# A change to a kernel

A Trainium2 kernel in Tile. Each change is traced through the code before it is run; then its result is given, and at the end why.

## The inputs

From the reference program:

~~~python
D_MODEL = 1024
BATCH = 1
SEQ = 512
DEPTH = 2
N_MIXERS = 2
N_HEADS = 4
QK_DIM = D_MODEL // (2 * N_HEADS)
V_DIM = D_MODEL // N_HEADS
CHUNK = 128
GATE_CAP = 15.0
CONV_WIDTH = 3
D_FF = 4 * D_MODEL
EPS = 1e-6
N_MLSTM_LAYERS = (DEPTH + 1) // 2
N_CONV_LAYERS = DEPTH // 2
QK_COLS = N_HEADS * QK_DIM
MLSTM_IN = 2 * QK_COLS + 2 * D_MODEL + 2 * N_HEADS
CONV_IN = 3 * D_MODEL
kernel_name = "hybrid_mlstm_shortconv_sqrelu"
_drawn_inputs = setup_inputs
def setup_inputs(seed: int = 0) -> dict:
    key = jax.random.key(seed)
    ks = jax.random.split(key, 12)
    f32 = jnp.float32
    x = jax.random.normal(ks[0], (BATCH, SEQ, D_MODEL), f32)
    norm_g = 1.0 + 0.05 * jax.random.normal(ks[1], (DEPTH, 4, D_MODEL), f32)
    w_in_mlstm = jax.random.normal(ks[2], (N_MLSTM_LAYERS, D_MODEL, MLSTM_IN), f32) * D_MODEL ** -0.5
    i_bias = -3.0 + 0.1 * jax.random.normal(ks[3], (N_MLSTM_LAYERS, N_HEADS), f32)
    f_bias = (jnp.linspace(3.0, 6.0, N_HEADS, dtype=f32)[None, :]
              + 0.1 * jax.random.normal(ks[4], (N_MLSTM_LAYERS, N_HEADS), f32))
    b_gates_mlstm = jnp.concatenate([i_bias, f_bias], axis=-1)
    g_hnorm = 1.0 + 0.05 * jax.random.normal(ks[5], (N_MLSTM_LAYERS, D_MODEL), f32)
    w_out_mlstm = jax.random.normal(ks[6], (N_MLSTM_LAYERS, D_MODEL, D_MODEL), f32) * D_MODEL ** -0.5
    w_in_conv = jax.random.normal(ks[7], (N_CONV_LAYERS, D_MODEL, CONV_IN), f32) * D_MODEL ** -0.5
    w_conv = jax.random.normal(ks[8], (N_CONV_LAYERS, CONV_WIDTH, D_MODEL), f32) * CONV_WIDTH ** -0.5
    w_out_conv = jax.random.normal(ks[9], (N_CONV_LAYERS, D_MODEL, D_MODEL), f32) * D_MODEL ** -0.5
    w_mlp_up = jax.random.normal(ks[10], (DEPTH, D_MODEL, D_FF), f32) * D_MODEL ** -0.5
    w_mlp_down = jax.random.normal(ks[11], (DEPTH, D_FF, D_MODEL), f32) * D_FF ** -0.5
    return {"x": x, "norm_g": norm_g, "w_in_mlstm": w_in_mlstm, "b_gates_mlstm": b_gates_mlstm,
            "g_hnorm": g_hnorm, "w_out_mlstm": w_out_mlstm, "w_in_conv": w_in_conv,
            "w_conv": w_conv, "w_out_conv": w_out_conv, "w_mlp_up": w_mlp_up,
            "w_mlp_down": w_mlp_down}
def setup_inputs(seed=0):
    import zlib
    import numpy as np
    out = dict(_drawn_inputs(seed))
    spreads = {}
    factors = {}
    for name, (base, spread) in spreads.items():
        noise = np.random.default_rng([zlib.crc32(name.encode()), seed]).standard_normal(out[name].shape)
        drawn = base * np.exp(spread * noise) if base else spread * noise
        out[name] = __import__('jax').numpy.asarray(drawn.astype(out[name].dtype))
    for name, factor in factors.items():
        out[name] = (out[name] * factor).astype(out[name].dtype)
    return out
~~~

## The kernel

This version passes the check below.

~~~python
from contextlib import ExitStack
import concourse.bass as bass
import concourse.tile as tile
from concourse import mybir
from concourse.masks import make_identity
from concourse._compat import with_exitstack
F32 = mybir.dt.float32
F32R = mybir.dt.float32r
BF16 = mybir.dt.bfloat16
AF = mybir.ActivationFunctionType
ALU = mybir.AluOpType
P = 128
D = 1024
S = 512
NT = S // P
KO = D // P
H = 4
DK = 128
DV = 256
VA = DV + 1
QK = H * DK
FF = 4 * D
G = 4
CAP = 15.0
EPS = 1e-6
PB = 4
STEPS = ((0, 2), (2, 4))
NW = 8
NT2 = 7
@with_exitstack
def tile_hybrid_trunk(
    ctx: ExitStack,
    tc: tile.TileContext,
    x: bass.AP,
    norm_g: bass.AP,
    w_in_mlstm: bass.AP,
    b_gates: bass.AP,
    g_hnorm: bass.AP,
    w_out_mlstm: bass.AP,
    w_in_conv: bass.AP,
    w_conv: bass.AP,
    w_out_conv: bass.AP,
    w_up: bass.AP,
    w_dn: bass.AP,
    out: bass.AP,
):
    nc = tc.nc
    x2, out2 = x[0], out[0]
    const = ctx.enter_context(tc.tile_pool(name="const", bufs=1))
    big = ctx.enter_context(tc.tile_pool(name="big", bufs=1))
    ps = ctx.enter_context(tc.tile_pool(name="ps", bufs=1, space=bass.MemoryType.PSUM))
    def psum(tag, bufs):
        return ps.tile([P, 512], F32, tag=tag, name=tag, bufs=bufs)
    def pu():
        return psum("pu", 4)
    def pd():
        return psum("pd", 2)
    def pt():
        return psum("pt", 2)
    def half_kb(dtype=F32, n=512):
        return big.tile([P, n], dtype, tag="t2", name="t2", bufs=NT2)
    def split(dst_hi, dst_lo, src):
        nc.scalar.copy(dst_hi, src)
        nc.vector.tensor_tensor(out=dst_lo, in0=src, in1=dst_hi.bitcast(F32), op=ALU.subtract)
    def piece(src, a):
        raw = big.tile([P, 1024], F32, tag="raw", name="raw", bufs=3)
        nc.sync.dma_start(raw.rearrange("p (a b) -> p a b", a=a), src)
        w = big.tile([P, 2, 1024], F32R, tag="w", name="w", bufs=NW)
        split(w[:, 0, :], w[:, 1, :], raw)
        return w.rearrange("p s (a b) -> p s a b", a=a)
    def cols_piece(wm, c0):
        return piece(wm[:, c0 : c0 + P].rearrange("(ko p) m -> p ko m", p=P), KO)
    def mm3(o, lhs, rhs, first, last):
        lh, ll = lhs
        rh, rl = rhs
        nc.tensor.matmul(o, lh, rh, start=first, stop=False)
        nc.tensor.matmul(o, lh, rl, start=False, stop=False)
        nc.tensor.matmul(o, ll, rh, start=False, stop=last)
    def proj_T(o, w, xT, t0, t1):
        for ko in range(KO):
            mm3(
                o[:, t0 * P : t1 * P],
                (w[:, 0, ko, :], w[:, 1, ko, :]),
                (xT[0][:, t0:t1, ko, :], xT[1][:, t0:t1, ko, :]),
                ko == 0,
                ko == KO - 1,
            )
    def proj_T_many(sources, xT, then):
        n = min(PB, len(sources))
        ws = [cols_piece(*src) for src in sources[:n]]
        os = [pu() for _ in range(n)]
        for t0, t1 in STEPS:
            for i in range(n):
                proj_T(os[i], ws[i], xT, t0, t1)
                if t1 == NT:
                    then(i, os[i])
        for i in range(n, len(sources)):
            w = cols_piece(*sources[i])
            o = pu()
            proj_T(o, w, xT, 0, NT)
            then(i, o)
    ident = const.tile([P, P], F32, name="ident")
    make_identity(nc, ident)
    identb = const.tile([P, P], BF16, name="identb")
    make_identity(nc, identb)
    mhalf = const.tile([P, 2], F32, name="mhalf")
    nc.vector.memset(mhalf, -0.5)
    def gain(i, k):
        g = const.tile([P, D], F32, tag="gain", name="gain", bufs=2)
        nc.sync.dma_start(g, norm_g[i, k].partition_broadcast(P))
        return g
    def small(n=1):
        return const.tile([P, n], F32, tag="small", name="small", bufs=16)
    def rstd_of(ms2):
        r = small()
        nc.vector.scalar_tensor_tensor(
            out=r, in0=ms2[:, 0:1], scalar=EPS, in1=ms2[:, 1:2], op0=ALU.add, op1=ALU.add
        )
        nc.gpsimd.tensor_tensor(out=r, in0=r, in1=mhalf[:, 0:1], op=ALU.pow)
        return r
    def junk(n):
        return big.tile([P, n], BF16, tag="junk", name="junk", bufs=1)
    def half_ms(src, ms2, hf):
        nc.scalar.activation(
            junk(512), src, AF.Square, scale=float(D) ** -0.5, accum_out=ms2[:, hf : hf + 1]
        )
    def x_tile():
        return big.tile([P, H * VA], F32, tag="xr", name="xr", bufs=4)
    def acc_tile():
        return big.tile([P, H * VA], F32, tag="acc", name="acc", bufs=4)
    def new_xT():
        return [
            big.tile([P, NT, KO, P], F32R, tag=f"xT{s}", name=f"xT{s}", bufs=1) for s in range(2)
        ]
    def halves(n=2):
        return [slice(i * D // n, (i + 1) * D // n) for i in range(n)]
    def pre_norm(t, xt, g, xT):
        ms = small(2)
        for hf, hs in enumerate(halves()):
            half_ms(xt[:, hs], ms, hf)
        r = rstd_of(ms)
        for q, hs in enumerate(halves()):
            xn = half_kb()
            nc.vector.scalar_tensor_tensor(
                out=xn, in0=xt[:, hs], scalar=r, in1=g[:, hs], op0=ALU.mult, op1=ALU.mult
            )
            tp = pt()
            for k in range(4):
                nc.tensor.transpose(tp[:, k * P : (k + 1) * P], xn[:, k * P : (k + 1) * P], ident)
            hi = xT[0][:, t, 4 * q : 4 * q + 4, :].rearrange("p k n -> p (k n)")
            lo = xT[1][:, t, 4 * q : 4 * q + 4, :].rearrange("p k n -> p (k n)")
            split(hi, lo, tp)
    def add_normed(yg, ms2, xt, store):
        r = rstd_of(ms2)
        for hs in halves():
            nc.vector.scalar_tensor_tensor(
                out=xt[:, hs], in0=yg[:, hs], scalar=r, in1=xt[:, hs], op0=ALU.mult, op1=ALU.add
            )
            if store is not None:
                nc.sync.dma_start(store[:, hs], xt[:, hs])
    def hb():
        return big.tile([P, 2, S], F32R, tag="hb", name="hb", bufs=8)
    def scratch(a, b):
        return big.tile([P, a, b], F32, tag="w", name="scratch", bufs=NW)
    def out_proj(wm, hT, g, tail):
        ws = {}
        ygs, mss = [None] * NT, [None] * NT
        def ks(o, t, hf, k0, k1):
            for k in range(k0, k1):
                w = ws[hf][k // 2]
                mm3(
                    o,
                    (hT[k][:, 0, t * P : (t + 1) * P], hT[k][:, 1, t * P : (t + 1) * P]),
                    (w[:, 0, k % 2, :], w[:, 1, k % 2, :]),
                    k == 0,
                    k == KO - 1,
                )
        def done(o, t, hf):
            hs = halves()[hf]
            if hf == 0:
                ygs[t] = acc_tile()
                mss[t] = small(2)
            half_ms(o, mss[t], hf)
            nc.vector.tensor_tensor(out=ygs[t][:, hs], in0=o, in1=g[:, hs], op=ALU.mult)
            if hf == 1:
                tail(t, ygs[t], mss[t])
        for tp, hf in ((0, 0), (0, 1), (1, 0), (1, 1)):
            if tp == 0:
                ws[hf] = [
                    piece(
                        wm[2 * i * P : 2 * (i + 1) * P, halves()[hf]].rearrange(
                            "(k p) m -> p k m", p=P
                        ),
                        2,
                    )
                    for i in range(4)
                ]
            ts = (2 * tp, 2 * tp + 1)
            os = [pd() for _ in ts]
            if (tp, hf) == (0, 0):
                for o, t in zip(os, ts):
                    ks(o, t, hf, 0, KO - 2)
                for o, t in zip(os, ts):
                    ks(o, t, hf, KO - 2, KO)
                    done(o, t, hf)
            else:
                for o, t in zip(os, ts):
                    ks(o, t, hf, 0, KO)
                    done(o, t, hf)
    xT = new_xT()
    g0 = gain(0, 0)
    for t in range(NT):
        xt = x_tile()
        nc.sync.dma_start(xt[:, :D], x2[t * P : (t + 1) * P, :])
        pre_norm(t, xt, g0, xT)
    wi = w_in_mlstm[0]
    vrow = half_kb(n=P)[0:32, :]
    nc.sync.dma_start(vrow[0:24, :], w_conv[0].rearrange("k (j p) -> (k j) p", p=P))
    nc.sync.dma_start(vrow[24:32, :], g_hnorm[0].rearrange("(j p) -> j p", p=P))
    vps = pt()
    nc.tensor.transpose(vps[:, 0:32], vrow, ident[0:32, 0:32])
    vcol = const.tile([P, 32], F32, name="vcol")
    nc.vector.tensor_copy(vcol, vps[:, 0:32])
    graw = big.tile([P, KO, 2 * H], F32, tag="raw", name="graw", bufs=3)
    nc.sync.dma_start(
        graw, wi[:, 2 * QK + 2 * D : 2 * QK + 2 * D + 2 * H].rearrange("(ko p) m -> p ko m", p=P)
    )
    gw = big.tile([P, KO, P], F32R, tag="hb", name="gw", bufs=8)
    nc.gpsimd.memset(gw.bitcast(F32), 0.0)
    for e in range(2):
        split(
            gw[:, :, 32 * e : 32 * e + H],
            gw[:, :, 64 + 32 * e : 64 + 32 * e + H],
            graw[:, :, e * H : (e + 1) * H],
        )
    bg = const.tile([P, 1], F32, name="bg")
    nc.gpsimd.memset(bg, 0.0)
    bcol = b_gates[0].rearrange("(n one) -> n one", one=1)
    nc.sync.dma_start(bg[0:H, :], bcol[0:H])
    nc.sync.dma_start(bg[32 : 32 + H, :], bcol[H : 2 * H])
    bgc = const.tile([P, 1], F32, name="bgc")
    nc.vector.tensor_scalar(out=bgc, in0=bg, scalar1=1.0 / CAP, scalar2=None, op0=ALU.mult)
    qT = [None] * H
    kT = [None] * H
    qk = [None] * H
    gp = pd()
    for t0, t1 in STEPS:
        for ko in range(KO):
            for part in range(2):
                nc.tensor.matmul(
                    gp[:, t0 * P : t1 * P],
                    gw[:, ko, :],
                    xT[part][:, t0:t1, ko, :],
                    start=ko == 0 and part == 0,
                    stop=ko == KO - 1 and part == 1,
                )
    def take_qk(i, o):
        h = i // 2
        if i % 2 == 0:
            qk[h] = big.tile([P, 2, S], F32, tag="hb", name="qk", bufs=8)
            nc.scalar.mul(qk[h][:, 1, :], o, float(DK) ** -0.5)
            kT[h] = qk[h][:, 1, :]
        else:
            nc.vector.tensor_copy(qk[h][:, 0, :], o)
            qT[h] = qk[h][:, 0, :]
    proj_T_many(
        [(wi, (QK if i % 2 == 0 else 0) + (i // 2) * DK) for i in range(2 * H)], xT, take_qk
    )
    row_tiles = [scratch(4, S) for _ in range(2)]
    row_i = [0]
    def rows():
        i = row_i[0]
        row_i[0] += 1
        return row_tiles[i // 4][0:H, i % 4, :]
    GR = 32 + H
    glow, th = half_kb()[0:GR, :], half_kb()[0:GR, :]
    nc.vector.tensor_copy(glow, gp[64 : 64 + GR, :])
    nc.vector.tensor_tensor(out=glow, in0=gp[0:GR, :], in1=glow, op=ALU.add)
    nc.scalar.activation(th, glow, AF.Tanh, bias=bgc[0:GR], scale=1.0 / CAP)
    thi, thf = th[0:H, :], th[32:GR, :]
    e, u, lnu, nb = rows(), rows(), rows(), rows()
    nc.scalar.activation(e, thf, AF.Exp, scale=-CAP)
    nc.vector.tensor_scalar(out=u, in0=e, scalar1=1.0, scalar2=None, op0=ALU.add)
    nc.scalar.activation(lnu, u, AF.Ln)
    nc.vector.tensor_scalar(out=u, in0=u, scalar1=1.0, scalar2=None, op0=ALU.subtract)
    nc.vector.reciprocal(u, u)
    nc.vector.tensor_tensor(out=e, in0=e, in1=u, op=ALU.mult)
    nc.vector.tensor_tensor(out=lnu, in0=lnu, in1=e, op=ALU.mult)
    reset = rows()
    nc.gpsimd.memset(reset, 1.0)
    nc.gpsimd.memset(reset.rearrange("h (c l) -> h c l", l=P)[:, :, 0:1], 0.0)
    nc.vector.tensor_tensor_scan(nb, reset, lnu, 0.0, op0=ALU.mult, op1=ALU.add)
    T1 = half_kb()
    nc.gpsimd.memset(T1, 0.0)
    a = T1[0:H, :]
    nc.vector.scalar_tensor_tensor(
        out=a, in0=thi, scalar=CAP, in1=nb, op0=ALU.mult, op1=ALU.add
    )
    M = rows()
    mprev = const.tile([H, NT + 1], F32, name="mprev")
    nc.gpsimd.memset(mprev, 0.0)
    for c in range(NT):
        cs = slice(c * P, (c + 1) * P)
        nc.vector.tensor_tensor_scan(
            M[:, cs], a[:, cs], a[:, cs], mprev[:, c : c + 1], op0=ALU.max, op1=ALU.max
        )
        last = slice((c + 1) * P - 1, (c + 1) * P)
        nc.vector.tensor_tensor(
            out=mprev[:, c + 1 : c + 2], in0=M[:, last], in1=nb[:, last], op=ALU.subtract
        )
    def by_chunk(r):
        return r.rearrange("h (c l) -> h c l", l=P)
    M3 = by_chunk(M)
    nc.vector.tensor_tensor(
        out=by_chunk(T1[32 : 32 + H, :]),
        in0=mprev[:, 0:NT].unsqueeze(2).broadcast_to([H, NT, P]),
        in1=M3,
        op=ALU.subtract,
    )
    nc.vector.tensor_tensor(out=T1[64 : 64 + H, :], in0=nb, in1=M, op=ALU.subtract)
    nc.vector.tensor_tensor(
        out=by_chunk(T1[96 : 96 + H, :]),
        in0=by_chunk(a),
        in1=M3[:, :, P - 1 : P].broadcast_to([H, NT, P]),
        op=ALU.subtract,
    )
    cps = pt()
    for c in range(NT):
        nc.tensor.transpose(cps[:, c * P : (c + 1) * P], T1[:, c * P : (c + 1) * P], ident)
    cp4 = cps.rearrange("p (c q m) -> p c q m", c=NT, q=4)
    acol = const.tile([P, NT, H], F32, name="acol")
    nc.scalar.copy(acol, cp4[:, :, 0, 0:H])
    ecol = const.tile([P, NT, 3, H], F32, name="ecol")
    nc.scalar.activation(ecol, cp4[:, :, 1:4, 0:H], AF.Exp)
    lastp = half_kb(n=P)
    nc.gpsimd.tensor_copy(lastp, ident[:, P - 1 : P].to_broadcast([P, P]))
    dps = pt()
    nc.tensor.matmul(dps[:, 0 : NT * H], lastp, ecol[:, :, 0, :], start=True, stop=True)
    dec = const.tile([P, NT, H], F32, name="dec")
    nc.vector.tensor_copy(dec.rearrange("p c h -> p (c h)"), dps[:, 0 : NT * H])
    M2 = big.tile([P, S], F32R, tag="t2", name="M2", bufs=NT2)[0:GR, :]
    nc.gpsimd.memset(M2.bitcast(F32), 0.0)
    split(M2[0:H, :], M2[32:GR, :], M)
    sel = big.tile([P, H, P], F32R, tag="t2", name="sel", bufs=NT2)[0:GR, :, :]
    nc.gpsimd.memset(sel.bitcast(F32), 0.0)
    for h in range(H):
        for p0 in (0, 32):
            nc.vector.tensor_copy(
                sel[p0 : p0 + H, h, :],
                ident[p0 : p0 + H, p0 + h : p0 + h + 1].to_broadcast([H, P]),
            )
    DT = scratch(4, S).rearrange("p h (c l) -> p h c l", c=NT)
    for h in range(H):
        mb = pt()
        nc.tensor.matmul(mb, sel[:, h, :], M2, start=True, stop=True)
        for c in range(NT):
            nc.scalar.activation(
                DT[:, h, c, :],
                mb[:, c * P : (c + 1) * P],
                AF.Exp,
                bias=acol[:, c, h : h + 1],
                scale=-1.0,
            )
        nc.gpsimd.affine_select(
            out=DT[:, h, :, :],
            in_=DT[:, h, :, :],
            compare_op=ALU.is_ge,
            fill=0.0,
            base=0,
            pattern=[[0, NT], [1, P]],
            channel_multiplier=-1,
        )
    v = [x_tile().rearrange("p (h e) -> p h e", h=H) for _ in range(NT)]
    for t in range(NT):
        nc.gpsimd.memset(v[t][:, :, DV : DV + 1], 1.0)
    def v_half(hf, then):
        c0 = 2 * QK + hf * 512
        ws = [
            piece(
                wi[2 * i * P : 2 * (i + 1) * P, c0 : c0 + 512].rearrange("(k p) m -> p k m", p=P),
                2,
            )
            for i in range(4)
        ]
        for t in range(NT):
            o = pu()
            for ko in range(KO):
                mm3(
                    o,
                    (xT[0][:, t, ko, :], xT[1][:, t, ko, :]),
                    (ws[ko // 2][:, 0, ko % 2, :], ws[ko // 2][:, 1, ko % 2, :]),
                    ko == 0,
                    ko == KO - 1,
                )
            nc.scalar.copy(
                v[t][:, 2 * hf : 2 * hf + 2, 0:DV], o.rearrange("p (h e) -> p h e", h=2)
            )
            then(t)
    comb = [None] * NT
    Pm = scratch(NT, S)
    kw = scratch(NT, S)
    C = [None] * H
    Cs = [big.tile([P, H, VA], F32, tag="hb", name="C", bufs=8) for _ in range(2)]
    def scores(c):
        cs = slice(c * P, (c + 1) * P)
        sp = pd()
        for h in range(H):
            nc.tensor.matmul(
                sp[:, h * P : (h + 1) * P], kT[h][:, cs], qT[h][:, cs], start=True, stop=True
            )
        nc.vector.tensor_tensor(
            out=Pm[:, c, :].rearrange("p (h l) -> p h l", h=H),
            in0=sp.rearrange("p (h l) -> p h l", h=H),
            in1=DT[:, :, c, :],
            op=ALU.mult,
        )
        if c < NT - 1:
            kp = pd()
            for h in range(H):
                nc.tensor.transpose(kp[:, h * P : (h + 1) * P], kT[h][:, cs], ident)
            nc.vector.tensor_tensor(
                out=kw[:, c, :].rearrange("p (h l) -> p h l", h=H),
                in0=kp.rearrange("p (h l) -> p h l", h=H),
                in1=ecol[:, c, 2, :].unsqueeze(2).broadcast_to([P, H, P]),
                op=ALU.mult,
            )
    def core(c, hf):
        cs = slice(c * P, (c + 1) * P)
        if hf == 0:
            comb[c] = acc_tile().rearrange("p (h e) -> p h e", h=H)
        for h in range(2 * hf, 2 * hf + 2):
            ip = pt()
            nc.tensor.matmul(
                ip[:, 0:VA], Pm[:, c, h * P : (h + 1) * P], v[c][:, h, :], start=True, stop=True
            )
            if c == 0:
                nc.scalar.copy(comb[c][:, h, :], ip[:, 0:VA])
            else:
                ep = pd()
                nc.tensor.matmul(ep[:, 0:VA], qT[h][:, cs], C[h], start=True, stop=True)
                nc.scalar.mul(comb[c][:, h, :], ep[:, 0:VA], ecol[:, c, 0, h : h + 1])
                nc.vector.tensor_tensor(
                    out=comb[c][:, h, :], in0=comb[c][:, h, :], in1=ip[:, 0:VA], op=ALU.add
                )
            if c < NT - 1:
                vp = pd()
                nc.tensor.matmul(
                    vp[:, 0:VA], kw[:, c, h * P : (h + 1) * P], v[c][:, h, :], start=True, stop=True
                )
                Cn = Cs[c % 2][:, h, :]
                if c == 0:
                    nc.vector.tensor_copy(Cn, vp[:, 0:VA])
                else:
                    nc.vector.scalar_tensor_tensor(
                        out=Cn,
                        in0=C[h],
                        scalar=dec[:, c, h : h + 1],
                        in1=vp[:, 0:VA],
                        op0=ALU.mult,
                        op1=ALU.add,
                    )
                C[h] = Cn
        hs = slice(2 * hf, 2 * hf + 2)
        r = small(2)
        den = comb[c][:, hs, DV:VA].rearrange("p h one -> p (h one)")
        nc.vector.scalar_tensor_tensor(
            out=r, in0=den, scalar=-1.0, in1=ecol[:, c, 1, hs], op0=ALU.mult, op1=ALU.max
        )
        nc.vector.tensor_tensor(out=r, in0=r, in1=den, op=ALU.max)
        nc.vector.reciprocal(r, r)
        ms = small(2)
        for i in range(2):
            nc.scalar.activation(
                junk(DV), comb[c][:, 2 * hf + i, 0:DV], AF.Square, scale=float(DV) ** -0.5,
                accum_out=ms[:, i : i + 1],
            )
        f = small(2)
        nc.vector.tensor_tensor(out=f, in0=r, in1=r, op=ALU.mult)
        nc.vector.tensor_tensor(out=f, in0=f, in1=ms, op=ALU.mult)
        nc.vector.tensor_scalar(out=f, in0=f, scalar1=EPS, scalar2=None, op0=ALU.add)
        nc.gpsimd.tensor_tensor(out=f, in0=f, in1=mhalf, op=ALU.pow)
        nc.vector.tensor_tensor(out=f, in0=f, in1=r, op=ALU.mult)
        for i in range(2):
            hh = comb[c][:, 2 * hf + i, 0:DV]
            nc.vector.tensor_scalar(
                out=hh, in0=hh, scalar1=f[:, i : i + 1], scalar2=None, op0=ALU.mult
            )
    hT = [None] * KO
    def take_o(j, o):
        sg = half_kb()
        nc.scalar.activation(sg, o, AF.Sigmoid)
        h, e0 = j // 2, (j % 2) * P
        tp = pt()
        for c in range(NT):
            nc.tensor.transpose(tp[:, c * P : (c + 1) * P], comb[c][:, h, e0 : e0 + P], ident)
        pr = half_kb()
        nc.vector.scalar_tensor_tensor(
            out=pr, in0=tp, scalar=vcol[:, 24 + j : 25 + j], in1=sg, op0=ALU.mult, op1=ALU.mult
        )
        hT[j] = hb()
        split(hT[j][:, 0, :], hT[j][:, 1, :], pr)
    v_half(0, scores)
    v_half(1, lambda c: core(c, 0))
    for j in range(KO):
        w = cols_piece(wi, 2 * QK + D + j * P)
        o = pu()
        proj_T(o, w, xT, 0, 4)
        if j < NT:
            core(j, 1)
        take_o(j, o)
    xs = [None] * NT
    def tail_to(gn, nxt):
        def tail(t, yg, ms2):
            if nxt is None:
                add_normed(yg, ms2, xs[t], out2[t * P : (t + 1) * P, :])
            else:
                add_normed(yg, ms2, xs[t], None)
                pre_norm(t, xs[t], gn, nxt)
        return tail
    for t in range(NT):
        xs[t] = x_tile()
        nc.sync.dma_start(xs[t][:, :D], x2[t * P : (t + 1) * P, :])
    xT2 = new_xT()
    out_proj(w_out_mlstm[0], hT, gain(0, 1), tail_to(gain(0, 2), xT2))
    def mlp(i, xT, gy, tail):
        hs = {}
        def take(j, o):
            r = half_kb()
            nc.scalar.activation(r, o, AF.Relu)
            q = half_kb()
            nc.vector.scalar_tensor_tensor(
                out=q, in0=o, scalar=0.0, in1=r, op0=ALU.max, op1=ALU.mult
            )
            hs[j] = hb()
            split(hs[j][:, 0, :], hs[j][:, 1, :], q)
        def up(g):
            if g == 0:
                proj_T_many([(w_up[i], j * P) for j in range(G)], xT, take)
            else:
                for j in range(g * G, (g + 1) * G):
                    w = cols_piece(w_up[i], j * P)
                    o = pu()
                    proj_T(o, w, xT, 0, 4)
                    take(j, o)
        NG = FF // P // G
        ys = [None] * NT
        mss = [None] * NT
        def down(g):
            ws = [
                piece(w_dn[i][j * P : (j + 1) * P, :].rearrange("p (a m) -> p a m", a=1), 1)
                for j in range(g * G, (g + 1) * G)
            ]
            for t in range(NT):
                if g == 0:
                    ys[t] = acc_tile()
                    mss[t] = small(2)
                for hf in range(2):
                    o = pd()
                    for k in range(G):
                        hk = hs[g * G + k]
                        mm3(
                            o,
                            (hk[:, 0, t * P : (t + 1) * P], hk[:, 1, t * P : (t + 1) * P]),
                            (
                                ws[k][:, 0, 0, hf * 512 : (hf + 1) * 512],
                                ws[k][:, 1, 0, hf * 512 : (hf + 1) * 512],
                            ),
                            k == 0,
                            k == G - 1,
                        )
                    yh = ys[t][:, hf * 512 : (hf + 1) * 512]
                    if g == 0:
                        nc.scalar.copy(yh, o)
                    else:
                        nc.vector.tensor_tensor(out=yh, in0=yh, in1=o, op=ALU.add)
                    if g == NG - 1:
                        half_ms(yh, mss[t], hf)
                        nc.gpsimd.tensor_tensor(
                            out=yh, in0=yh, in1=gy[:, hf * 512 : (hf + 1) * 512], op=ALU.mult
                        )
                if g == NG - 1:
                    tail(t, ys[t], mss[t])
        up(0)
        for g in range(NG):
            if g + 1 < NG:
                up(g + 1)
            down(g)
    xT3 = new_xT()
    mlp(0, xT2, gain(0, 3), tail_to(gain(1, 0), xT3))
    us = {}
    yT = [None] * KO
    def take_c(i, o):
        j, what = i // 3, i % 3
        if what == 0:
            us["c"] = half_kb()
            nc.scalar.copy(us["c"], o)
        elif what == 1:
            u = big.tile([P, S + 2], F32, tag="u", name="u", bufs=1)
            nc.gpsimd.memset(u[:, 0:2], 0.0)
            nc.vector.tensor_tensor(out=u[:, 2:], in0=o, in1=us["c"], op=ALU.mult)
            y = half_kb()
            nc.vector.tensor_scalar(
                out=y, in0=u[:, 0:S], scalar1=vcol[:, j : j + 1], scalar2=None, op0=ALU.mult
            )
            for k in range(1, 3):
                nc.vector.scalar_tensor_tensor(
                    out=y,
                    in0=u[:, k : k + S],
                    scalar=vcol[:, 8 * k + j : 8 * k + j + 1],
                    in1=y,
                    op0=ALU.mult,
                    op1=ALU.add,
                )
            us["y"] = y
        else:
            q = half_kb()
            nc.vector.tensor_tensor(out=q, in0=o, in1=us["y"], op=ALU.mult)
            yT[j] = hb()
            split(yT[j][:, 0, :], yT[j][:, 1, :], q)
    seg = (D, 2 * D, 0)
    proj_T_many(
        [(w_in_conv[0], seg[i % 3] + (i // 3) * P) for i in range(3 * KO)], xT3, take_c
    )
    xT4 = new_xT()
    out_proj(w_out_conv[0], yT, gain(1, 1), tail_to(gain(1, 2), xT4))
    mlp(1, xT4, gain(1, 3), tail_to(None, None))
_INS = [
    "x", "norm_g", "w_in_mlstm", "b_gates_mlstm", "g_hnorm", "w_out_mlstm", "w_in_conv",
    "w_conv", "w_out_conv", "w_mlp_up", "w_mlp_down",
]
_OUTS = [((1, 512, 1024), "float32")]
def kernel(**inputs):
    import numpy as _np
    import concourse.bacc as _bacc
    import concourse.tile as _tile
    from concourse import mybir as _mybir
    from concourse.bass_utils import run_bass_kernel_spmd as _run
    nc = _bacc.Bacc("TRN2", target_bir_lowering=False, num_devices=1)
    arrays, args = {}, []
    for name in _INS:
        a = _np.ascontiguousarray(inputs[name])
        arrays[f"in_{name}_dram"] = a
        args.append(nc.dram_tensor(f"in_{name}_dram", a.shape, _mybir.dt.from_np(a.dtype), kind="ExternalInput").ap())
    for i, (shape, dtype) in enumerate(_OUTS):
        dt = _mybir.dt.from_np(_np.dtype(dtype))
        args.append(nc.dram_tensor(f"out_{i}_dram", shape, dt, kind="ExternalOutput").ap())
    with _tile.TileContext(nc) as tc:
        tile_hybrid_trunk(tc, *args)
    r = _run(nc, [arrays], core_ids=[0])
    got = tuple(r.results[0][f"out_{i}_dram"] for i in range(len(_OUTS)))
    return got[0]
~~~

## The check

Each version is built for the chip and then run in the instruction-level simulator with its race detector on. The run must end, and the outputs must be finite and agree with the reference within bounds. A version can fail by a data race, a semaphore race, a deadlock, NaN or inf, wrong values, a read of memory that it has not written, or a refusal by the build. The simulator fills memory that was never written with NaN and refuses most reads of bytes that still belong to an earlier tile. Tile gives a tile its slot at its first write; tiles of one tag take their slots in the order in which the code first writes them, while other ready work may be reordered; a deadlock over slots is found when the kernel is built.

## Change 1, to the kernel above

~~~diff
--- before.py
+++ after.py
@@ -26,7 +26,8 @@
 PB = 4
 STEPS = ((0, 2), (2, 4))
 NW = 8
-NT2 = 7
+NT2 = 8
+LATE = 3
 @with_exitstack
 def tile_hybrid_trunk(
     ctx: ExitStack,
@@ -85,13 +86,26 @@
                 ko == 0,
                 ko == KO - 1,
             )
+    queue = []
+    def put_off(n, fn):
+        queue.append([n, fn])
+    def step():
+        for item in queue:
+            item[0] -= 1
+        while queue and queue[0][0] <= 0:
+            queue.pop(0)[1]()
+    def flush(n=0):
+        while len(queue) > n:
+            queue.pop(0)[1]()
     def proj_T_many(sources, xT, then):
         n = min(PB, len(sources))
         ws = [cols_piece(*src) for src in sources[:n]]
         os = [pu() for _ in range(n)]
         for t0, t1 in STEPS:
+            flush(NT - t1)
             for i in range(n):
                 proj_T(os[i], ws[i], xT, t0, t1)
+                step()
                 if t1 == NT:
                     then(i, os[i])
         for i in range(n, len(sources)):
@@ -139,22 +153,29 @@
         for hf, hs in enumerate(halves()):
             half_ms(xt[:, hs], ms, hf)
         r = rstd_of(ms)
-        for q, hs in enumerate(halves()):
+        xns = []
+        for hs in halves():
             xn = half_kb()
             nc.vector.scalar_tensor_tensor(
                 out=xn, in0=xt[:, hs], scalar=r, in1=g[:, hs], op0=ALU.mult, op1=ALU.mult
             )
-            tp = pt()
-            for k in range(4):
-                nc.tensor.transpose(tp[:, k * P : (k + 1) * P], xn[:, k * P : (k + 1) * P], ident)
-            hi = xT[0][:, t, 4 * q : 4 * q + 4, :].rearrange("p k n -> p (k n)")
-            lo = xT[1][:, t, 4 * q : 4 * q + 4, :].rearrange("p k n -> p (k n)")
-            split(hi, lo, tp)
+            xns.append(xn)
+        def turn():
+            for q, xn in enumerate(xns):
+                tp = pt()
+                for k in range(4):
+                    nc.tensor.transpose(
+                        tp[:, k * P : (k + 1) * P], xn[:, k * P : (k + 1) * P], ident
+                    )
+                hi = xT[0][:, t, 4 * q : 4 * q + 4, :].rearrange("p k n -> p (k n)")
+                lo = xT[1][:, t, 4 * q : 4 * q + 4, :].rearrange("p k n -> p (k n)")
+                split(hi, lo, tp)
+        put_off(LATE, turn)
     def add_normed(yg, ms2, xt, store):
         r = rstd_of(ms2)
-        for hs in halves():
+        for hf, hs in enumerate(halves()):
             nc.vector.scalar_tensor_tensor(
-                out=xt[:, hs], in0=yg[:, hs], scalar=r, in1=xt[:, hs], op0=ALU.mult, op1=ALU.add
+                out=xt[:, hs], in0=yg[hf], scalar=r, in1=xt[:, hs], op0=ALU.mult, op1=ALU.add
             )
             if store is not None:
                 nc.sync.dma_start(store[:, hs], xt[:, hs])
@@ -178,14 +199,15 @@
         def done(o, t, hf):
             hs = halves()[hf]
             if hf == 0:
-                ygs[t] = acc_tile()
+                yg = acc_tile()
+                ygs[t] = [yg[:, h] for h in halves()]
                 mss[t] = small(2)
             half_ms(o, mss[t], hf)
-            nc.vector.tensor_tensor(out=ygs[t][:, hs], in0=o, in1=g[:, hs], op=ALU.mult)
+            nc.vector.tensor_tensor(out=ygs[t][hf], in0=o, in1=g[:, hs], op=ALU.mult)
             if hf == 1:
                 tail(t, ygs[t], mss[t])
-        for tp, hf in ((0, 0), (0, 1), (1, 0), (1, 1)):
-            if tp == 0:
+        for tq, hf in ((0, 0), (0, 1), (1, 0), (1, 1)):
+            if tq == 0:
                 ws[hf] = [
                     piece(
                         wm[2 * i * P : 2 * (i + 1) * P, halves()[hf]].rearrange(
@@ -195,18 +217,20 @@
                     )
                     for i in range(4)
                 ]
-            ts = (2 * tp, 2 * tp + 1)
+            ts = (2 * tq, 2 * tq + 1)
             os = [pd() for _ in ts]
-            if (tp, hf) == (0, 0):
+            if (tq, hf) == (0, 0):
                 for o, t in zip(os, ts):
                     ks(o, t, hf, 0, KO - 2)
                 for o, t in zip(os, ts):
                     ks(o, t, hf, KO - 2, KO)
                     done(o, t, hf)
+                    step()
             else:
                 for o, t in zip(os, ts):
                     ks(o, t, hf, 0, KO)
                     done(o, t, hf)
+                    step()
     xT = new_xT()
     g0 = gain(0, 0)
     for t in range(NT):
@@ -554,6 +578,7 @@
                 if g == 0:
                     ys[t] = acc_tile()
                     mss[t] = small(2)
+                yg = []
                 for hf in range(2):
                     o = pd()
                     for k in range(G):
@@ -575,11 +600,13 @@
                         nc.vector.tensor_tensor(out=yh, in0=yh, in1=o, op=ALU.add)
                     if g == NG - 1:
                         half_ms(yh, mss[t], hf)
+                        yg.append(half_kb())
                         nc.gpsimd.tensor_tensor(
-                            out=yh, in0=yh, in1=gy[:, hf * 512 : (hf + 1) * 512], op=ALU.mult
+                            out=yg[hf], in0=yh, in1=gy[:, hf * 512 : (hf + 1) * 512], op=ALU.mult
                         )
-                if g == NG - 1:
-                    tail(t, ys[t], mss[t])
+                        if hf == 1:
+                            tail(t, yg, mss[t])
+                    step()
         up(0)
         for g in range(NG):
             if g + 1 < NG:
~~~

### Trace

1. The hunks, in order.
 - `NT2 = 8` and `LATE = 3`: tag `t2` goes from seven to eight slots of 2 KiB.
 - `queue` is a Python-time list, with no memory of its own; `put_off`, `step` and `flush` act on it.
 - `proj_T_many`: `flush(NT - t1)` before each step, `step()` after each `proj_T`.
 - `pre_norm`: both `xn` (tag `t2`) are computed at once. The transposes into `pt()` and the `split` into `xT` move into `turn`, queued by `put_off(LATE, turn)`.
 - `add_normed`: `yg` becomes a list of halves.
 - `out_proj`: `ygs[t]` becomes a list, `tp` is renamed `tq`, and `step()` follows `done`.
 - `mlp.down`: GpSimd writes the product into a new `half_kb()`; `tail` is called at `hf == 1`; `step()` runs after each `t`.

2. Space. Per partition, `big` adds up to t2 16384, raw 12288, w 65536, junk 1024, xr 16512, acc 16512, xT 32768, hb 8 × 4128 = 33024 and u 2080, which is 196128 bytes. `const` holds two gains (8192), `ident` 512, `identb` 256 and about 1 to 1.5 KiB of small tiles. The total is near 206000 of the roughly 208 KiB (212992 bytes) that the Trainium skill's SBUF page calls usable. It fits, with more than 5 KiB left. PSUM stays at 4 + 2 + 2 banks.

3. The closures. Does `turn` bind a late `t` or `xns`? Each `pre_norm` call has its own `t`, `xT` and `xns`, so four queued turns keep four separate sets. The renaming `tq` covers every use in that loop.

4. `out_proj`. `yg[:, h] for h in halves()` gives two 512-column views; `done` writes `ygs[t][hf]` and `add_normed` reads `yg[hf]`. Names and shapes agree. Tails occur in the passes with `hf == 1`: t = 0 and 1, then t = 2 and 3. Count 3 falls by one per `step()`, so turn 0 runs after the first trip of pass (1,0), and turn 1 after its second. Turns 2 and 3 are left for the next `proj_T_many`, where `flush(2)` precedes reads of `t0:t1 = 0:2` and `flush(0)` precedes reads of 2:4. `up(0)` calls `proj_T_many` first, so xT2 and xT4 are written in code before they are read.

5. `mlp.down`, last group. Do eight `t2` slots suffice? At t = 0 the first writes are yg, yg, xn, xn, and the yg pair is finished by `add_normed`. The count of turn 0 goes 3 → 2 → 1 → 0 over the steps after t = 0, 1, 2. At t = 2, live tiles are the xn of t = 0 and 1 (four), the yg of t = 2 (two) and its xn (two): eight. Turn 0 then frees two before the yg of t = 3 in code order. The count meets the eight slots. The GpSimd multiply has SBUF operands only (`yh`, `gy`, `yg[hf]`), which is legal. Its product is no longer in `yh`, but the only later reader is `add_normed` through `yg`. `xT3` is read next by `proj_T_many`, which flushes.

6. The first use, at the top of the kernel: `for t in range(NT): xt = x_tile() ... pre_norm(t, xt, g0, xT)`. No `step()` stands in this loop, so every count stays 3.
 - t = 0: two `xn`, queue length 1, two `t2` slots taken.
 - t = 1: four slots taken.
 - t = 3: eight slots taken, queue length 4.
 Every `xn` has a reader still to come, namely the transposes in `turn`. No `turn` has been emitted.

7. What follows in the code: `vrow = half_kb(n=P)[0:32, :]` and a DMA into `vrow[0:24, :]`. This is the ninth first write on tag `t2`, with eight slots all held. Is anything flushed first? The lines between are `wi = w_in_mlstm[0]` and nothing more. The next `flush` or `step` in code order is in `proj_T_many`, called with `take_qk` far below. So `vrow` needs the release of an `xn`, and that release depends on the transposes of a turn emitted later.

8. Could the scheduler run turn 0 ahead of `vrow`, since it is ready work? Turn 0 writes `tp = pt()`, tag `pt`, two slots. Before it in code order on the same tag stands `vps = pt()` with `nc.tensor.transpose(vps[:, 0:32], vrow, ident[0:32, 0:32])`. Tiles of one tag are first written in code order, so turn 0's `tp` comes after the first write of `vps`. That write reads `vrow`. The chain is: `vrow` waits for a `t2` slot; the slot waits for turn 0's transposes; those wait, by tag order on `pt`, for the `vps` transpose; and that waits for `vrow`. It is a cycle. A free second `pt` slot does not help, because the order of first writes holds turn 0 back and not the slot count.

9. A second fault in the same region. `gp = pd()` is followed by matmuls that read `xT[part][:, t0:t1, ko, :]`, above the call to `proj_T_many`. `flush(2)` comes only inside that call, so all 32 matmuls read `xT` tiles that no instruction has yet written in code order. Since a slot is given at the first write, `xT` has no slot at that read; if it got past the build, it would be a read of unwritten memory. The later `split` into `xT` would be a write after those reads, not a producer for them.

10. The remaining `proj_T_many` calls. The conv one follows `mlp(0, ...)`, whose last turns are drained by the same `flush(2)` and `flush(0)`. At the end `nxt is None`, so nothing is queued and no turn is lost.

11. Ranking. The slot cycle of step 8 and the early read of step 9 are both certain on every schedule. The cycle is over slots, which is found when the kernel is built, before the simulator could refuse a read. The early read would come first only if the tracing itself rejected a read of an unwritten tile, which the printed lines do not settle. The forecast is a deadlock over the `t2` slots and the `pt` order, with the unwritten read as the main alternative.

Verdict before the run: it deadlocks (chance of passing: 2 in 100).

### Result

The version deadlocked.

~~~text
DeadlockException: Deadlock detected!
Tile u_4761 (needed by I-4762, InstMemset from kernel.py::626) is waiting for a slot of tag 'u' (without tag= or offset=, a tile's tag is its name) of pool 'big' (bufs=1); all of that tag's slots are held by u_4669.
Tile t2_136 (needed by I-137, InstDMACopy from kernel.py::242) is waiting for a slot of tag 't2' (without tag= or offset=, a tile's tag is its name) of pool 'big' (bufs=8); all of that tag's slots are held by t2_104, t2_106, t2_118, t2_120, t2_132, t2_134, t2_90, t2_92.
Tile xr_1583 (needed by I-1584, InstDMACopy from kernel.py::546) is waiting for a slot of tag 'xr' (without tag= or offset=, a tile's tag is its name) of pool 'big' (bufs=4); all of that tag's slots are held by xr_685, xr_686, xr_687, xr_688.
Tile gain_1967 (needed by I-1968, InstDMACopy from kernel.py::124) is waiting for a slot of tag 'gain' (without tag= or offset=, a tile's tag is its name) of pool 'const' (bufs=2); all of that tag's slots are held by gain_1593, gain_1595.
Tile raw_712 (needed by I-713, InstDMACopy from kernel.py::68) is waiting for a slot of tag 'raw' (without tag= or offset=, a tile's tag is its name) of pool 'big' (bufs=3); all of that tag's slots are held by raw_697, raw_702, raw_707.
If the tiles on a line above must be live at the same time, raise bufs= for their tag or give some of them another tag.
  line 674, in kernel: with _tile.TileContext(nc) as tc:
~~~

## Trying a fix

Steps 6 to 8 found it: `t2_136`, needed by the DMA into `vrow`, waits while the eight listed `t2` tiles, the queued `xn`, hold every slot. A repair must emit all turns before `vrow` and, for step 9, before the `gp` matmuls.

~~~diff
--- before.py
+++ after.py
@@ -238,4 +238,5 @@
         nc.sync.dma_start(xt[:, :D], x2[t * P : (t + 1) * P, :])
         pre_norm(t, xt, g0, xT)
+    flush()
     wi = w_in_mlstm[0]
     vrow = half_kb(n=P)[0:32, :]
~~~

The eight `xn` fit the eight slots. `flush()` then emits four turns in order, so their `pt` tiles precede `vps`, `vrow` can take a released slot, and `gp` reads a written `xT`. No space is added. Later turns are drained before their reads. The main risk is the last group of `mlp.down`, where six `xn` and two `yg` reach exactly eight live tiles; the next `yg` follows turn 0, so it should build. Chance of passing: 91 in 100.

The patched version passed the check.

The run confirms that the top of the kernel builds and passes with `flush()` there, though not on a chip. The patch cures the fault and gives up only deferral past that loop. "must emit all turns before `vrow`" overstates: one turn would free its slot; `gp` needs all four. "six `xn` and two `yg` reach exactly eight live tiles" is false: `step()` runs per `hf`, so four and two, six.

## Why change 1 failed

Tile orders first writes of one tag as the code does, so a tile's last reader must not depend, by data or through that order, on a tile that waits for its slot. Before the change, the transposes and `split` followed each `xn` at once, ahead of `vrow` and `vps`. The message names the slot wait and not the `pt` link, so that link is likely.

On a chip. The build stops while the instructions are being ordered, so no program exists and nothing reaches a chip.

The trace in hindsight. Steps 6 to 8 decided it, and they hold.

Step 1 is false in "`step()` after each `proj_T`": only the loop over `STEPS` has it, and `for i in range(n, len(sources))` has none. Step 1's "`step()` runs after each `t`" in `mlp.down` is false too: the line is indented inside `for hf in range(2)`, so it runs twice per `t`. Step 5's count fails with it: turn 0 reaches 0 at the end of t = 1, and at most six `t2` tiles are live in that loop, not eight. Its conclusion that eight slots suffice there still holds. Step 10 credits the wrong calls: only turn 3 is queued after `mlp(0, ...)`, `flush(2)` leaves it, and `step()` in the first pass of the conv `proj_T_many` runs it before `flush(0)`.

Step 9's second fault, the `gp` matmuls reading `xT` before any write, is not named by the message, and no run tested it alone. The patched version does not have it, since `flush()` emits all four turns above those matmuls. Step 11's doubt is settled: tracing did not reject that read before the deadlock was found.

To carry over. When a tile's last reader is moved into a deferred queue, check at every caller whether something drains the queue before the tag's next first write beyond its `bufs`. Where nothing does and all of that tag's slots are held by such tiles, the deferred code must not depend on that write, by data or by first-writing a tag behind a tile that depends on it. A deferred write must also be emitted before the code that reads it.
